# A change to a kernel

A Trainium2 kernel in Tile. Each change is traced through the code before it is run; then its result is given, and at the end why.

## The inputs

From the reference program:

~~~python
D_MODEL = 2048
BATCH = 1
SEQ = 512
DEPTH = 1
N_META = 16
CONV_K = 4
GDN_HEADS = 8
GDN_DK = 128
GDN_DV = 128
GDN_CHUNK = 64
GLA_HEADS = 4
GLA_DK = 128
GLA_DV = 256
GLA_CHUNK = 16
GLA_GATE_RANK = 16
GLA_GATE_NORMALIZER = 16.0
GDN_QK = GDN_HEADS * GDN_DK
GDN_V = GDN_HEADS * GDN_DV
GLA_QK = GLA_HEADS * GLA_DK
GLA_V = GLA_HEADS * GLA_DV
MIX_WIDTH = GDN_V + GLA_V
D_FF = -(-8 * D_MODEL // (3 * 256)) * 256
IN_SPLITS = (2 * GDN_QK + GDN_V, GDN_V, GDN_HEADS, GDN_HEADS, GLA_QK, GLA_QK, GLA_V, GLA_V, GLA_GATE_RANK)
D_IN = sum(IN_SPLITS)
IN_OFFSETS = tuple(int(i) for i in np.cumsum(IN_SPLITS)[:-1])
NORM_EPS = 1e-6
kernel_name = "hybrid_gdn_gla_meta_block"
_first_inputs = setup_inputs
_narrow_inputs = setup_inputs
~~~

The reference program's inputs, by name, type and shape:

~~~text
x: float32 [1, 512, 2048]
meta_tokens: float32 [16, 2048]
attn_norm_w: float32 [1, 2048]
w_in: float32 [1, 2048, 7200]
gdn_conv_w: float32 [1, 4, 3072]
gdn_a_log: float32 [1, 8]
gdn_dt_bias: float32 [1, 8]
gdn_norm_w: float32 [1, 128]
gla_gate_w2: float32 [1, 16, 512]
gla_gate_b: float32 [1, 512]
gla_norm_w: float32 [1, 256]
w_out: float32 [1, 2048, 2048]
ffn_norm_w: float32 [1, 2048]
w_gate: float32 [1, 2048, 5632]
w_up: float32 [1, 2048, 5632]
w_down: float32 [1, 5632, 2048]
final_norm_w: float32 [2048]
~~~

## The kernel

This version passes the check below. Parts that the changes do not touch are left out, as marked.

~~~python
import math
from contextlib import ExitStack
import concourse.bass as bass
import concourse.tile as tile
from concourse import mybir
from concourse.masks import make_identity
from concourse._compat import with_exitstack
F32 = mybir.dt.float32
F32R = mybir.dt.float32r
I32 = mybir.dt.int32
AF = mybir.ActivationFunctionType
ALU = mybir.AluOpType
AX = mybir.AxisListType.X
PSUM = bass.MemoryType.PSUM
DRAM = bass.MemoryType.DRAM
P = 128
D = 2048
KT = D // P
NM = 16
T = 512
NT = T // P
L = NM + T
HL = L // 2
DFF = 5632
# ... lines 25 to 32 left out
RAW = 2
WB = 3
DMA_NS = (500, 3500)
SEM_NS = 200
WARM = 9
ORDER = "q0 k0 a0 v0 q1 k1 v1 q2 k2 v2 q3 k3 v3 Q0 V0 V1 Q1 V2 V3 z0 z1 z2 z3 R0 R1 R2 R3"
ZC = 1
EAGER = 1
LATE = 3
SPARE = 2
LIM = 6500
SP_CONV = 2
SP_GLA = 2
SQ = 1
SG = 1
# ... lines 48 to 54 stand in the diff
class Clock:
    now = 0.0
    last = None
    dma = 0.0
    chain = 0.0
class Paced:
    def __init__(self, eng, clock, fixed, rate):
        self.eng, self.clock, self.fixed, self.rate = eng, clock, fixed, rate
        self.end = 0.0
    def __getattr__(self, name):
        f, ck = getattr(self.eng, name), self.clock
        def issue(*args, **kw):
            out = kw.get("out", args[0] if args else None)
            if name == "dma_start":
                ck.dma = max(ck.dma + DMA_NS[0], ck.chain + DMA_NS[1])
            elif self.rate is None:
                n = math.prod(out.shape[1:])
                cost = n / 2.4 * (1 if kw.get("rhs", out).dtype == F32R else 4) + 4
                ck.now += cost
                ck.chain = max(ck.chain, ck.now) + SEM_NS
            elif hasattr(out, "shape"):
                hop = SEM_NS - 60 if ck.last is not self else 0
                ck.last = self
                self.end = max(self.end, ck.now, ck.chain + hop) + self.fixed + math.prod(out.shape[1:]) / self.rate
                ck.chain = self.end + 60
# ... lines 80 to 86 left out
):
    nc = tc.nc
    clock = Clock()
    V, A, G, PE, SP = (Paced(*a) for a in (
        (nc.vector, clock, 80, 0.96), (nc.scalar, clock, 170, 1.4), (nc.gpsimd, clock, 200, 0.8),
        (nc.tensor, clock, 0, None), (nc.sync, clock, 0, 1.0)))
    mm = PE.matmul
    LN_EXP = "natural_log_exp_and_others"
    def pool(stack, name, **kw):
        return stack.enter_context(tc.tile_pool(name=name, bufs=kw.pop("bufs", 1), **kw))
# ... lines 97 to 99 left out
    psM = pool(ctx, "psM", bufs=4, space=PSUM)
# ... lines 101 to 108 left out
    def pm(name):
        return psM.tile([P, 512], F32, name=name, tag="m")
    live, promised = [0], [0]
    def ta(name, w=L):
        live[0] += 1
        return ar.tile([P, 536], F32, name=name, tag="a")[:, 0:w]
    def tb(name, dt=F32):
        return mx.tile([P, 2, P], dt, name=name, tag="b", bufs=TB)
    def two(ap):
        return ap.rearrange("p (h c) -> p h c", h=2)
# ... lines 119 to 127 stand in the diff
        clock.chain = clock.now
    def step(t):
        clock.chain = clock.now
        clock.dma = 0.0
        t[1] = math.inf
        try:
            t[1] = (next(t[0]) or 0) + max(clock.chain, clock.dma)
        except StopIteration:
            tasks.remove(t)
    def spawn(gen):
        tasks.append([gen, 0])
    def drain():
        while tasks:
            clock.now += 500
            tick()
    def need(ok):
        stop = clock.now + 1e6
        while not ok():
            assert clock.now < stop
            clock.now += 200
            tick()
    hooks = []
    flags = set()
    def until(f):
        while f not in flags:
            yield
    def free(n):
        live[0] -= n
    def room(n, spare):
        while live[0] + n > AR - spare:
            yield
    def room_now(n):
        promised[0] -= n
        need(lambda: live[0] + n <= AR)
    held = {}
    def acquire(tag, n=1):
        while held.get(tag, 0) >= n:
            yield
        held[tag] = held.get(tag, 0) + 1
    def release(tag):
        held[tag] -= 1
    granules = []
    state = {"dma": 0, "split": 0}
    def grow(i):
        while len(granules) <= i and jobs:
            next_job()
    def fetch(i, eng=A):
        grow(i)
        while state["dma"] <= min(i, len(granules) - 1):
            g = granules[state["dma"]]
            pl, tag, n = g.get("place", (None, "raw", RAW))
            g["raw"] = (pl or wp).tile([P, g["kk"], g["cols"]], F32, name="raw", tag=tag, bufs=n)
            for ap, c in g["loads"]:
                eng.dma_start(out=g["raw"][:, :, c:c + ap.shape[-1]], in_=ap)
            state["dma"] += 1
    def split(i):
        grow(i)
        while state["split"] <= min(i, len(granules) - 1):
            fetch(state["split"])
            g = granules[state["split"]]
            state["split"] += 1
            raw = g.pop("raw")
            if "split" in g:
                g["w"] = g["split"](raw)
# ... lines 192 to 195 left out
            A.copy(out=h, in_=raw)
            V.tensor_tensor(out=l, in0=raw, in1=h.bitcast(F32), op=ALU.subtract)
            g["w"] = (h, l)
    def run_granules(a, b):
        for i in range(a, b):
            g = granules[i]
            split(i + WB - 2)
            fetch(i + WB + RAW - 2)
            for n, u in enumerate(g["units"]):
                u(*g["w"])
                clock.chain = clock.now
                if n == (5 if hooks else 0):
                    split(i + WB - 1)
                if hooks:
                    hooks.pop(0)()
                else:
                    tick()
            split(i + WB - 1)
            g.pop("w", None)
            if g["after"]:
                g["after"]()
    A.preload_act_table_set(LN_EXP)
    ident = const.tile([P, P], F32, name="ident")
    make_identity(nc, ident)
    onesR = const.tile([P, P], F32R, name="onesR")
    ones = onesR.bitcast(F32)
    one_c = const.tile([P, 1], F32, name="one_c")
    V.memset(one_c, 1.0)
    V.tensor_copy(out=onesR, in_=one_c.to_broadcast([P, P]))
# ... lines 225 to 232 left out
    mt = [mx.tile([P, 4, 2, P], F32, name="nt", tag="nt", bufs=2).rearrange("p a b c -> p (a b c)") for _ in range(2)]
    A.dma_start(out=rowsA[96:112], in_=attn_w.rearrange("o (r c) -> (o r) c", c=P))
    A.dma_start(out=rowsA[112:128], in_=ffn_w.rearrange("o (r c) -> (o r) c", c=P))
    A.dma_start(out=rowsA[0:96], in_=conv_w.rearrange("o i (t c) -> (o i t) c", c=P))
    for g in range(2):
        A.dma_start(out=mt[g][0:NM], in_=meta[:, 1024 * g:1024 * g + 1024])
# ... lines 239 to 254 left out
    def t_consts():
        G.affine_select(out=tri, in_=ones, pattern=[[1, P]], compare_op=ALU.is_ge, fill=0.0, base=0,
                        channel_multiplier=-1)
        G.tensor_tensor(out=suR, in0=ones, in1=tri, op=ALU.subtract)
# ... lines 259 to 266 left out
        def blocks(dst, step, w):
            n, m = dst.shape[1:]
            G.affine_select(out=dst, in_=ones[:, 0:n * m].rearrange("p (n m) -> p n m", m=m),
                            pattern=[[-step, n], [0, m]], compare_op=ALU.is_ge, fill=0.0, base=0, channel_multiplier=1)
            G.affine_select(out=dst, in_=dst, pattern=[[step, n], [0, m]], compare_op=ALU.is_ge, fill=0.0,
# ... lines 272 to 278 left out
        SP.dma_start(out=rowsB[0:1], in_=gdn_w)
        SP.dma_start(out=rowsB[1:3], in_=gla_w.rearrange("o (r c) -> (o r) c", c=P))
        SP.dma_start(out=rowsB[3:7], in_=gate_b.rearrange("o (r c) -> (o r) c", c=P))
        SP.dma_start(out=alog_b, in_=a_log[0].partition_broadcast(P))
        SP.dma_start(out=dtb_b, in_=dt_bias[0].partition_broadcast(P))
        SP.dma_start(out=idd[0:32, :], in_=ident[0:32, 0:32])
        SP.dma_start(out=idd[32:33, :], in_=ident[64:65, 0:32])
        yield
        cps = pm("cps")
        PE.transpose(out=cps[:, 0:P], in_=rowsB, identity=ident)
        V.tensor_copy(out=colB, in_=cps[:, 0:8])
        flags.add("consts")
    def rstd_of(dst, ssq, n):
        A.activation(out=dst, in_=ssq, func=AF.Ln, bias=eps_c[0:ssq.shape[0]], scale=1.0 / n)
        A.activation(out=dst, in_=dst, func=AF.Exp, scale=-0.5)
    def row_bcast(*jobs):
        for _, cols, dg in jobs:
            n, t = cols.shape
            V.tensor_tensor(out=dg[0:n, 0:t * n].rearrange("p (t n) -> p t n", n=n),
                            in0=ident[0:n, None, 0:n].to_broadcast([n, t, n]),
                            in1=cols.unsqueeze(2).to_broadcast([n, t, n]), op=ALU.mult)
        yield
        for dst, cols, dg in jobs:
            n, t = cols.shape
            ps = pm("rb")
            mm(out=ps[:, 0:t * n], lhsT=ones[0:n, :], rhs=dg[0:n, 0:t * n], start=True, stop=True)
            V.tensor_copy(out=dst, in_=ps[:, 0:t * n])
# ... lines 306 to 311 left out
    ssq = const.tile([P, NT, 4], F32, name="ssq")
    ssm4 = const.tile([NM, 4], F32, name="ssm4")
    ssm = const.tile([NM, 1], F32, name="ssm")
    rs4 = const.tile([P, NT], F32, name="rs4")
    xq = [[ta(f"x{g}_{t}", 512) for t in range(NT)] for g in range(4)]
    def load_x(g):
        for t in range(NT):
            SP.dma_start(out=xq[g][t], in_=xv[:, t, 512 * g:512 * g + 512])
    def n_meta():
        mps = pm("mps")
        for k in range(KT):
            PE.transpose(out=mps[:, NM * k:NM * k + NM], in_=mt[k // 8][0:NM, P * (k % 8):P * (k % 8) + P],
                         identity=ident[0:NM, 0:NM])
        mtmp = flat(tb("mtmp")).rearrange("p (k c) -> p k c", c=NM)
        V.tensor_tensor(out=mtmp, in0=mps[:, 0:256].rearrange("p (k c) -> p k c", c=NM),
                        in1=aw.unsqueeze(2).to_broadcast([P, KT, NM]), op=ALU.mult)
        for i, n in enumerate((nA, nB)):
            A.copy(out=n[0][:, :, 0:NM], in_=mtmp[:, 8 * i:8 * i + 8, :])
            V.tensor_tensor(out=n[1][:, :, 0:NM], in0=mtmp[:, 8 * i:8 * i + 8, :],
                            in1=n[0][:, :, 0:NM].bitcast(F32), op=ALU.subtract)
    n_done = [0]
    def n_tile(k):
        ps = pm("xT")
        for t in range(NT):
            PE.transpose(out=ps[:, P * t:P * t + P], in_=xq[k // 4][t][:, P * (k % 4):P * (k % 4) + P],
                         identity=ident)
        h, l = nk(k)
        A.activation(out=h[:, NM:L], in_=ps, func=AF.Copy, scale=aw[:, k:k + 1])
        V.scalar_tensor_tensor(out=l[:, NM:L], in0=ps, scalar=aw[:, k:k + 1], in1=h[:, NM:L].bitcast(F32),
                               op0=ALU.mult, op1=ALU.subtract)
# ... lines 342 to 345 left out
        A.activation(out=junk(), in_=xq[g][t], func=AF.Square, accum_out=ssq[:, t, g:g + 1])
    def m_sq(g):
        A.activation(out=junk()[0:NM], in_=mt[g // 2][0:NM, 512 * (g % 2):512 * (g % 2) + 512], func=AF.Square,
                     accum_out=ssm4[:, g:g + 1])
    def t_norm():
        V.tensor_reduce(out=rs4, in_=ssq, axis=AX, op=ALU.add)
        V.tensor_reduce(out=ssm, in_=ssm4, axis=AX, op=ALU.add)
        rstd_of(rs4, rs4, D)
        rstd_of(ssm, ssm, D)
        yield
        yield from row_bcast((R1[:, 0:NM], ssm, mx.tile([P, L], F32, name="dg", tag="sg1", bufs=SG)),
                             (R1[:, NM:L], rs4, mx.tile([P, L], F32, name="dg", tag="sq", bufs=SQ)))
        flags.add("R1")
    w_in_v = w_in[0].rearrange("(k p) c -> p k c", p=P)
    def job(loads, evac, full=True, cols=256, mw=P, kk=4, after=None, mid=None, begin=None, hv=None):
# ... lines 361 to 363 left out
        def unit(ct, k, i):
            def f(wh, wl):
                if k == 0:
                    if ct == 0 and begin:
                        begin()
                    bank[ct] = [pd("dn") for _ in hv]
                w_h, w_l = (w[:, i, mw * ct:mw * ct + mw] for w in (wh, wl))
                need(lambda: k < n_done[0])
                n_h, n_l = nk(k)
                for lhs, mov, pi in ((w_h, n_h, 0), (w_h, n_l, 1), (w_l, n_h, 2)):
                    for hi, (a, b) in enumerate(hv):
                        mm(out=bank[ct][hi][0:mw, 0:b - a], lhsT=lhs, rhs=mov[:, a:b],
                           start=(k == 0 and pi == 0), stop=(k == KT - 1 and pi == 2))
                if k == KT - 1:
                    need(lambda: "R1" in flags)
# ... lines 379 to 381 left out
        for g in range(KT // kk):
            granules.append(dict(
                loads=[(w_in_v[:, kk * g:kk * g + kk, c0:c0 + w], c) for c0, w, c in loads], kk=kk, cols=cols,
                units=[unit(ct, kk * g + i, i) for ct in range(nct) for i in range(kk)],
                after=after if g == KT // kk - 1 else mid if g == KT // kk // 2 - 1 else None))
    def r1_evac(dst):
        def ev(ct, ps, a, b):
            V.tensor_tensor(out=dst[ct][:, a:b], in0=ps, in1=R1[0:ps.shape[0], a:b], op=ALU.mult)
# ... lines 390 to 401 left out
    def ab_job():
        hv = [(0, HL), (HL, L)]
        bank = []
        def split_ab(raw):
            w = wp.tile([P, 8, 64], F32R, name="wab", tag="wh", bufs=WB)
            A.copy(out=w[:, :, 0:32], in_=raw)
            V.tensor_tensor(out=w[:, :, 32:64], in0=raw, in1=w[:, :, 0:32].bitcast(F32), op=ALU.subtract)
            return (w,)
        def unit(k):
            def f(w):
                if k == 0:
                    bank.extend(pd("dn") for _ in hv)
                n_h, n_l = nk(k)
                for rows, mov, first in ((32, n_l, False), (64, n_h, False)) if k else ((64, n_h, True), (32, n_l, False)):
                    for ps, (a, b) in zip(bank, hv):
                        mm(out=ps[0:rows, 0:HL], lhsT=w[:, k % 8, 0:rows], rhs=mov[:, a:b], start=first,
                           stop=(k == KT - 1 and rows == 64))
                if k == KT - 1:
                    for ps, (a, b) in zip(bank, hv):
                        V.tensor_tensor(out=abT[:, a:b], in0=ps[0:64, 0:HL], in1=R1[0:64, a:b], op=ALU.mult)
                    spawn(t_ab())
            return f
        for g in range(2):
            granules.append(dict(
                loads=[(w_in_v[:, 8 * g:8 * g + 8, c0:c0 + 16], c) for c0, c in ((O_LO, 0), (O_A, 16))],
                kk=8, cols=32, split=split_ab, units=[unit(8 * g + i) for i in range(8)], after=None))
    def t_ab():
        yield from until("consts")
        V.memset(tokc, 0.0)
        ps = pm("abt")
# ... lines 432 to 435 left out
        V.tensor_copy(out=tokc[0:NM, 0, :], in_=halves[0:NM, 0, 0:32])
        V.tensor_copy(out=tokc[:, 1:NCH, :], in_=halves[:, 1:NCH, 0:32])
        V.tensor_tensor(out=tokc[0:NM, 0, :], in0=tokc[0:NM, 0, :], in1=halves[0:NM, 0, 32:64], op=ALU.add)
        V.tensor_tensor(out=tokc[:, 1:NCH, :], in0=tokc[:, 1:NCH, :], in1=halves[:, 1:NCH, 32:64], op=ALU.add)
        bc = lambda ap: ap[:, None, :].to_broadcast([P, NCH, GH])
        V.tensor_tensor(out=t1, in0=tokc[:, :, 16:24], in1=bc(dtb_b), op=ALU.add)
        yield
        A.activation(out=t2, in_=t1, func=AF.Abs)
        A.activation(out=t2, in_=t2, func=AF.Exp, scale=-1.0)
        A.activation(out=t2, in_=t2, func=AF.Ln, bias=one_c)
        A.activation(out=nea, in_=alog_b, func=AF.Exp)
        A.activation(out=bT, in_=tokc[:, :, 24:32], func=AF.Exp, scale=-1.0)
        yield
        V.scalar_tensor_tensor(out=t1, in0=t1, scalar=0.0, in1=t2, op0=ALU.max, op1=ALU.add)
        V.scalar_tensor_tensor(out=t1, in0=t1, scalar=-1.0, in1=bc(nea), op0=ALU.mult, op1=ALU.mult)
        V.tensor_tensor(out=gT, in0=t1, in1=rowm.unsqueeze(2).to_broadcast([P, NCH, GH]), op=ALU.mult)
        V.tensor_scalar(out=bT, in0=bT, scalar1=1.0, scalar2=None, op0=ALU.add)
        V.reciprocal(out=bT, in_=bT)
        V.tensor_copy(out=gTH, in_=gT)
        V.tensor_tensor(out=gTL, in0=gT, in1=gTH.bitcast(F32), op=ALU.subtract)
        yield
        ps = pm("gc")
        for i, m in enumerate((tri, su, ones)):
            mm(out=ps[:, 40 * i:40 * i + 40], lhsT=m, rhs=flat(gT), start=True, stop=True)
        A.activation(out=exg.rearrange("p i c h -> p (i c h)"), in_=ps[:, 0:120], func=AF.Exp)
        V.tensor_scalar(out=neg_egc, in0=exg[:, 0], scalar1=-1.0, scalar2=None, op0=ALU.mult)
# ... lines 462 to 465 left out
        A.activation(out=dst, in_=src, func=AF.Exp, scale=-1.0)
        A.activation(out=dst, in_=dst, func=AF.Ln, bias=one_c)
        A.activation(out=dst, in_=dst, func=AF.Exp, scale=-1.0)
# ... lines 469 to 473 left out
        V.tensor_tensor(out=t, in0=t, in1=sg, op=ALU.mult)
# ... lines 475 to 479 left out
        A.activation(out=sq, in_=t, func=AF.Square)
        A.copy(out=sH, in_=sq)
        V.tensor_tensor(out=sL, in0=sq, in1=sH.bitcast(F32), op=ALU.subtract)
# ... lines 483 to 504 left out
        A.activation(out=acc, in_=pre[:, o:L], func=AF.Copy, scale=colA[:, t:t + 1])
# ... lines 506 to 639 left out
        SP.dma_start(out=ym, in_=dy[32:34, 0:32].rearrange("x s c -> s x c"))
        yield
        V.transpose(out=flat(xc), in_=flat(yc))
# ... lines 643 to 756 left out
    def t_norm_o(tiles):
        ps = None
        for i, t in enumerate(tiles):
# ... lines 760 to 762 left out
            if i == 0:
                ps = pm("on")
            for pi, sq in enumerate(pair):
                mm(out=ps, lhsT=onesR, rhs=sq, start=(i == 0 and pi == 0), stop=(i == len(tiles) - 1 and pi == 1))
            if i < len(tiles) - 1:
                release("sq")
        rstd_of(rs, ps, P * len(tiles))
# ... lines 770 to 775 left out
    def gate_job(base, j, **kw):
        def begin():
            room_now(2)
            zss[base, j] = [ta("zt", T) for _ in range(2)]
        def ev(ct, ps, a, b):
            V.tensor_tensor(out=zss[base, j][ct], in0=ps, in1=R1[:, a:b], op=ALU.mult)
        kw.setdefault("after", lambda: flags.add(("z", base, j)))
        job([((O_Z if base == 0 else O_LR) + 256 * j, 256, 0)], ev, full=False, begin=begin, **kw)
    def t_gate(base, j):
        yield from until(("z", base, j))
        zs = zss.pop((base, j))
        for z in zs:
            yield from t_silu(z, T)
        for i in range(2):
# ... lines 790 to 792 left out
            SP.dma_start(out=mixd[base + 2 * j + i], in_=om)
            yield
        free(4)
        flags.add(("mix", base, j))
    lqk, lvs = {}, {}
    def gla_qk_job(j):
        def beginq():
            room_now(4)
            lqk[j] = [ta("lq", T) for _ in range(2)], [ta("lk") for _ in range(2)]
# ... lines 802 to 807 left out
        job([(O_LK + 256 * j, 256, 0)], evk, after=lambda: flags.add(("lk", j)))
    def gla_v_job(h):
        def begin():
            room_now(2)
            lvs[h] = [ta("lv") for _ in range(2)]
        def ev(ct, ps, a, b):
            V.tensor_tensor(out=lvs[h][ct][:, a:b], in0=ps, in1=R1[:, a:b], op=ALU.mult)
        job([(O_LV + 256 * h, 256, 0)], ev, begin=begin, after=lambda: flags.add(("lv", h)))
    def t_gla(h):
        yield from until(("lk", h // 2))
        if h > 0:
            yield from until(("levels", h - 1))
# ... lines 820 to 823 left out
        for o in (0, 32):
            SP.dma_start(out=w2h[o:o + NM], in_=w2[0, :, DK * h:DK * h + DK])
# ... lines 826 to 830 left out
        for a, b in ((0, HL), (HL, L)):
            ps = pm("lg")
            mm(out=ps[:, 0:HL], lhsT=w2h, rhs=abT[0:48, a:b], start=True, stop=True)
# ... lines 834 to 836 left out
        A.activation(out=e, in_=e, func=AF.Exp, scale=-1.0)
        A.activation(out=e, in_=e, func=AF.Ln, bias=one_c)
        yield
        V.tensor_tensor(out=F, in0=F, in1=e, op=ALU.subtract)
# ... lines 841 to 844 left out
        ps = pm("sc")
        for c in range(4):
            mm(out=ps[:, P * c:P * c + P], lhsT=kx[:, P * c:P * c + P], rhs=q[:, P * c:P * c + P],
               start=True, stop=True)
        V.tensor_tensor(out=scv, in0=ps.rearrange("p (c x) -> p c x", x=P),
                        in1=ident[:, None, :].to_broadcast([P, 4, P]), op=ALU.mult)
# ... lines 851 to 855 left out
        while s <= 64:
# ... lines 857 to 869 left out
            scored = clock.chain
            Fa, Ga = bv(F[:, lo:L]), bv(Gx[:, lo:L])
            nb = (L - lo) // (2 * s)
            G.tensor_tensor(out=Ga[:, :, 0, :], in0=Ga[:, :, 0, :],
                            in1=Fa[:, :, 1, s - 1:s].to_broadcast([P, nb, s]), op=ALU.add)
            G.tensor_tensor(out=Fa[:, :, 1, :], in0=Fa[:, :, 1, :],
                            in1=Fa[:, :, 0, s - 1:s].to_broadcast([P, nb, s]), op=ALU.add)
            summed, clock.chain = clock.chain, scored
            yield
            ps = pm("sc")
            for c in range(4):
                mm(out=ps[:, 64 * c:64 * c + 64], lhsT=(kx if s == 1 else ks)[:, P * c:P * c + P],
                   rhs=qe[:, 64 * c:64 * c + 64], start=True, stop=True)
            V.copy_predicated(scv.rearrange("p c (n two s) -> p c n two s", two=2, s=s)[:, :, :, 1, :],
                              cv(lm[s])[:, None, :, :].to_broadcast([P, 4, 64 // s, s]).bitcast(I32),
                              ps[:, 0:256].rearrange("p (c n s) -> p c n s", c=4, s=s))
            s *= 2
            clock.chain = max(clock.now, summed)
            yield
        tot = mx.tile([P, 4], F32, name="tot", tag="tot", bufs=2)
        A.activation(out=tot, in_=F[:, NM + P - 1:L:P], func=AF.Exp, scale=1.0 / 16.0)
        A.activation(out=Gx, in_=Gx, func=AF.Exp, scale=1.0 / 16.0)
        A.activation(out=F[:, NM:L], in_=F[:, NM:L], func=AF.Exp, scale=1.0 / 16.0)
        V.tensor_tensor(out=k, in0=k, in1=Gx, op=ALU.mult)
        V.tensor_tensor(out=q, in0=q, in1=F[:, NM:L], op=ALU.mult)
# ... lines 895 to 897 left out
        flags.add(("levels", h))
        yield from until(("lv", h))
        v = lvs.pop(h)
# ... lines 901 to 903 left out
        def by_token(c):
            n, o = CS[c], CO[c]
            pt = pm("lT")
            for i, t in enumerate((k, v[0], v[1])):
                PE.transpose(out=pt[0:n, P * i:P * i + P], in_=t[:, o:o + n], identity=ident)
# ... lines 909 to 915 left out
        for c in range(NCH):
            n, o = CS[c], CO[c]
            kt, vf = tok.pop(c)
            if c > 0:
                po = pm("lo")
                for i in range(2):
                    mm(out=po[:, P * i:P * i + P], lhsT=S[:, P * i:P * i + P], rhs=q[:, o - NM:o - NM + P],
                       start=True, stop=False)
                    mm(out=po[:, P * i:P * i + P], lhsT=vf[:, P * i:P * i + P], rhs=sc[:, o - NM:o - NM + P],
                       start=False, stop=True)
            if c < NCH - 1:
                pu = pm("lu")
                mm(out=pu[:, 0:256], lhsT=kt[0:n, 0:P], rhs=vf[0:n], start=True, stop=True)
# ... lines 929 to 940 left out
        spawn(t_gate(8, h))
    sMA, sH, sMB = ExitStack(), ExitStack(), ExitStack()
    mH, mL = [None] * KT, [None] * KT
    def mix_tile(k, pl, stage):
        h, l = (pl.tile([P, T], F32R, name=f"m{q}{k}") for q in "HL")
        SP.dma_start(out=stage, in_=mixd[k])
        def f():
            A.copy(out=h, in_=stage)
            V.tensor_tensor(out=l, in0=stage, in1=h.bitcast(F32), op=ALU.subtract)
            mH[k], mL[k] = h, l
        return f
    def mix_tiles(ks, pl, stage, done):
        pend = []
        ks = list(ks)
        while ks or pend:
            while ks and len(pend) < 3:
                k = ks.pop(0)
                pend.append((mix_tile(k, pl, stage()), clock.now + DMA_NS[1]))
                clock.dma = 0.0
            f, t = pend.pop(0)
            while clock.now < t:
# ... lines 962 to 965 left out
    def low_done():
# ... lines 967 to 973 left out
        spawn(t_mixA())
    jobs = ORDER.split()
    tiles = dict(q=2, k=2, v=2, a=0, Q=4, V=2, z=2, R=2)
    def next_job():
        gates = [o for o in jobs if o[0] in "zR"]
        ready = [o for o in gates if (("scanned", int(o[1]), ZC) if o[0] == "z" else ("levels", int(o[1]))) in flags]
# ... lines 980 to 982 left out
        elif others and (not ready or live[0] + promised[0] + tiles[others[0][0]] <= AR - SPARE):
# ... lines 984 to 991 left out
        elif o[0] == "a":
            ab_job()
        elif o[0] == "Q":
            gla_qk_job(j)
        elif o[0] == "V":
            gla_v_job(j)
        else:
            gate_job(0 if o[0] == "z" else 8, j, **(dict() if jobs else dict(mid=low_done)))
        if not jobs:
            state["in"] = len(granules)
            granules.extend(rest)
    w_out_v = w_out[0].rearrange("(k p) c -> p k c", p=P)
    hbox = {}
    def tok_major(banks, wv, kbase, ktot, cb, pairs, done, new, used=lambda k: None):
        for g in range(ktot // 2):
            def unit(t, i, g=g):
                def f(wh, wl):
# ... lines 1009 to 1012 left out
                    need(lambda: pairs(k))
                    hi, lo = pairs(k)
                    for pi, (lhs, mov) in enumerate(((hi, wh), (lo, wh), (hi, wl))):
                        mm(out=banks[t], lhsT=lhs[:, ts], rhs=mov[:, i, :],
                           start=(k == 0 and pi == 0), stop=(k == ktot - 1 and pi == 2))
                    if t == NT - 1:
# ... lines 1019 to 1022 left out
            granules.append(dict(
                loads=[(wv[:, kbase + 2 * g:kbase + 2 * g + 2, 512 * cb:512 * cb + 512], 0)], kk=2, cols=512,
                units=[unit(t, i) for t in range(NT) for i in range(2)], after=None))
    places = []
    def place():
        pl, tag = places.pop(0)
        return pl.tile([P, T], F32R, name="pl", tag=tag), (pl, tag)
    def t_places(n):
        while len(places) < n:
# ... lines 1032 to 1034 left out
    ssh = const.tile([P, NT, 4], F32, name="ssh")
    s1c = const.tile([P, NT], F32, name="s1c")
    r2c = const.tile([P, NT], F32, name="r2c")
    R2 = R1[:, 0:T]
    hd = dram.tile([P, NT, D], F32, name="hd", tag="hd", bufs=1)
    def junk2():
        return hbox["st"].tile([P, T], F32, name="jk", tag="jk", bufs=3)
    def wo_done(t, cb, ps):
        need(lambda: ("h", cb) in flags)
        hv = hbox["h"][cb][t]
        V.tensor_tensor(out=hv, in0=hv, in1=ps, op=ALU.add)
        A.activation(out=junk2(), in_=hv, func=AF.Square, accum_out=ssh[:, t, cb:cb + 1])
    def t_h(cb):
        h = hbox["h"][cb] = [hbox["hq"].tile([P, T], F32, name="h", tag=f"h{cb % 2}{t}") for t in range(NT)]
        for t in range(NT):
            A.dma_start(out=h[t], in_=xv[:, t, T * cb:T * cb + T])
            if t % 2:
                yield
        flags.add(("h", cb))
    B = [None] * (KT // 2)
    def t_scale():
        s = s1c
        rstd_of(s, ssh[:, :, 0], T)
        dg = hbox["dg"] = hbox["up"].tile([P, NT, P], F32, name="dgs", tag="dgs")
# ... lines 1059 to 1064 stand in the diff
        yield
        if cb == 0:
            yield from t_scale()
        for j in (2 * cb, 2 * cb + 1):
            bt = hbox["up"].tile([P, 4, 256], F32, name="bt", tag="t4", bufs=2)
            for i in range(2):
                k = 2 * j + i
                ps = pm("hT")
                c = 128 * (k % 4)
                for t in range(NT):
                    mm(out=ps[:, P * t:P * t + P], lhsT=h[t][:, c:c + P], rhs=hbox["dg"][:, t, :], start=True, stop=True)
# ... lines 1076 to 1096 stand in the diff
        if cb >= 2:
            places.extend((hbox["hq"], f"h{cb % 2}{t}") for t in range(NT))
        release("n2")
# ... lines 1100 to 1112 stand in the diff
    n_wo = len(granules)
    w_gate_v = w_gate[0].rearrange("(k p) c -> p k c", p=P)
    w_up_v = w_up[0].rearrange("(k p) c -> p k c", p=P)
    w_dn_v = w_down[0].rearrange("(k p) c -> p k c", p=P)
    KD = DFF // P
    NU = DFF // 128
# ... lines 1119 to 1126 stand in the diff
            f()
    def split_up(raw):
        r = raw.rearrange("p (j q) (m c) -> p j (q m) c", q=2, m=2)
        a21, a11, a22, a12 = (r[:, :, i, :] for i in range(4))
        up = hbox["up"]
        ah = up.tile([P, 2, 3, P], F32R, name="ah", tag="ah", bufs=UB)
        al = up.tile([P, 2, 3, P], F32R, name="al", tag="al", bufs=UB)
        sh = wp.tile([P, 2, 4, P], F32R, name="sh", tag="wh", bufs=WB)
# ... lines 1135 to 1140 stand in the diff
        last_split()
        between()
# ... lines 1143 to 1151 stand in the diff
                + [(sh[:, j, i, :], sl[:, j, i, :]) for i in range(4)] for j in range(2)],
    PRODUCTS = (((5, 5), (2, 1)), ((3, 6), (4, 4)), ((1, 3), (6, 2)), ((0, 0),))
    sgs = {}
    def up_block(n):
        banks = []
        wv, c0 = (w_gate_v, w_up_v)[n % 2], 256 * (n // 2)
        def evac():
            def two_(ps):
                return ps.rearrange("p (a b) -> p a b", a=2)
            if n % 2 == 0:
                need(lambda: "R2" in flags)
                sgs[0] = hbox["up"].tile([P, 4, 256], F32, name="sg", tag="t4", bufs=2)
            cu = sgs[0] if n % 2 == 0 else hbox["up"].tile([P, 4, 256], F32, name="up", tag="t4", bufs=2)
            p1 = hbox["up"].tile([P, 1, 256], F32, name="p1", tag="p1")
# ... lines 1166 to 1168 left out
            V.tensor_tensor(out=cu[:, 0:4:3, :], in0=p1.to_broadcast([P, 2, 256]), in1=two_(ba), op=ALU.add)
            yield
            V.tensor_tensor(out=cu[:, 1:3, :], in0=cu[:, 0:1, :].to_broadcast([P, 2, 256]), in1=two_(bb), op=ALU.add)
# ... lines 1172 to 1176 left out
            if n % 2 == 0:
                V.tensor_tensor(out=cu, in0=cu, in1=R2.unsqueeze(1).to_broadcast([P, 2, T]), op=ALU.mult)
# ... lines 1179 to 1181 left out
            else:
                V.tensor_tensor(out=cu, in0=cu, in1=sgs[0].rearrange("p (m h) c -> p m (h c)", m=2), op=ALU.mult)
                SP.dma_start(out=actd[n - 1:n + 1].rearrange("k p t -> p k t"), in_=cu)
            yield
        def at_end():
            steps = evac()
            late.extend([lambda: next(steps)] * 5)
        for g in range(4):
            def unit(i, b, g=g):
                def f(w):
# ... lines 1192 to 1198 stand in the diff
                        (wh, wl), x_ = w[i][wi], B[j][bi][0]
                        out = banks[b][:, 256 * half:256 * half + 256]
                        for pi, (lhs, mov) in enumerate(((wh, x_[:, 0:256]), (wh, x_[:, 256:512]), (wl, x_[:, 0:256]))):
                            mm(out=out, lhsT=lhs, rhs=mov, start=(j == 0 and half == 0 and pi == 0),
                               stop=(j == KT // 2 - 1 and half == len(PRODUCTS[b]) - 1 and pi == 2))
                    if n == NU - 1 and b == 3:
                        places.extend(p_ for _, p_ in B[j])
                return f
            granules.append(dict(
                loads=[(wv[:, 4 * g:4 * g + 4, c0:c0 + 256], 0)], kk=4, cols=256, split=split_up,
                units=[unit(i, b) for i in range(2) for b in range(4)],
                after=at_end if g == 3 else None))
# ... lines 1211 to 1216 stand in the diff
    ov = out.rearrange("b (t p) d -> p (b t) d", p=P)
# ... lines 1218 to 1224 stand in the diff
        h, fwb = hbox["hf"], hbox["fwb"]
        dn_done(t, cb, ps)
        hv = h[:, t, 512 * cb:512 * cb + 512]
        A.activation(out=junk2(), in_=hv, func=AF.Square, accum_out=ssf[:, t, cb:cb + 1])
        r = rf[:, t:t + 1]
        if cb == 3:
            V.tensor_reduce(out=r, in_=ssf[:, t, :], axis=AX, op=ALU.add)
            rstd_of(r, r, D)
        V.tensor_tensor(out=hv, in0=hv, in1=fwb[:, 512 * cb:512 * cb + 512], op=ALU.mult)
        if cb == 3:
            for c, eng in ((0, V), (1, A), (2, V), (3, A)):
                hv = h[:, t, 512 * c:512 * c + 512]
                if eng is V:
                    V.tensor_scalar(out=hv, in0=hv, scalar1=r, scalar2=None, op0=ALU.mult)
                else:
                    A.activation(out=hv, in_=hv, func=AF.Copy, scale=r)
                SP.dma_start(out=ov[:, t, 512 * c:512 * c + 512], in_=hv)
# ... lines 1242 to 1254 stand in the diff
            yield from t_places(2)
            (h, ph), (l, pl) = place(), place()
            A.copy(out=h, in_=raw)
            V.tensor_tensor(out=l, in0=raw, in1=h.bitcast(F32), op=ALU.subtract)
            dst[key] = h, l, ph, pl
            yield
    kb = [sum(KBLK[:i]) for i in range(len(KBLK) + 1)]
    LK = kb[-2]
    for k0, k1 in zip(kb[:-2], kb[1:-1]):
        def used(k, k0=k0):
            places.extend(acts[k0 + k][2:])
        for cb in range(4):
            tok_major({}, w_dn_v, k0, k1 - k0, cb, lambda k, k0=k0: (k0 + k in acts) and acts[k0 + k][0:2], dn_done,
                      lambda: pd("dwn"), used if cb == 3 else lambda k: None)
    def run_last():
        for t in range(NT):
            ts = slice(P * t, P * t + P)
            for cb in range(4):
                ps = pm("dwn")
                for k in range(LK, KD):
                    wh, wl = lw[k, cb][0:2]
                    hi, lo = acts[k][0:2]
                    for pi, (lhs, mov) in enumerate(((hi, wh), (lo, wh), (hi, wl))):
                        mm(out=ps, lhsT=lhs[:, ts], rhs=mov, start=(k == LK and pi == 0),
                           stop=(k == KD - 1 and pi == 2))
                dn_last(t, cb, ps)
    rest = granules[:]
    granules.clear()
    with tc.manual_schedule():
        load_x(0)
        fetch(0, SP)
        load_x(1)
        fetch(1, SP)
        load_x(2)
        load_x(3)
        warm = pm("warm")
        ones_w = mx.tile([P, L], F32R, name="ones_w", tag="sqH", bufs=SQ)[:, 0:512]
        V.tensor_copy(out=ones_w, in_=one_c.to_broadcast([P, 512]))
        for _ in range(WARM):
            mm(out=warm, lhsT=onesR, rhs=ones_w, start=True, stop=True)
        clock.now = clock.chain = 0.0
        cps = pm("cps")
        PE.transpose(out=cps[:, 0:P], in_=rowsA, identity=ident)
        V.tensor_copy(out=colA, in_=cps[:, 0:P])
# ... lines 1299 to 1304 left out
        squares_left = [lambda g=g, t=t: x_sq(g, t) for g in range(4) for t in range(NT)]
        squares_left[8:8] = [lambda g=g: m_sq(g) for g in range(4)]
        for k in range(4, KT):
            hooks.append(lambda k=k: n_tile(k))
            hooks.append(lambda n=2 if k < 12 else 1: [squares_left.pop(0)() for _ in range(n) if squares_left])
        def start():
            while squares_left:
                squares_left.pop(0)()
            free(16)
            for t in [t_norm(), t_consts()] + [t_pair(j) for j in range(4)]:
                spawn(t)
            tick()
        hooks.append(start)
        for h in range(LH):
            spawn(t_gla(h))
        i = 0
        while jobs or i < state["in"]:
            run_granules(i, i + 1)
            i += 1
        n_in = state["in"]
        run_granules(n_in, n_in + 1)
# ... lines 1326 to 1334 left out
        hbox["up"] = pool(sU, "up")
        hbox["h"] = {}
        for g in up_granules[2::3]:
            g["place"] = (hbox["up"], "raw", 1)
        places.extend((n2p, f"n{i}") for i in range(N2S))
        def t_mixB():
            yield from mix_tiles(range(8, KT), mixB, junk2, lambda: None)
            yield from t_h(0)
            yield 5000
            yield from t_h(1)
        mix_pool = lambda k: hbox["mixA"] if k < 8 else mixB
        spawn(t_mixB())
# ... lines 1347 to 1368 stand in the diff
        drain()
        run_last()
        sH.close()
        sMA.close()
_INS = ['x', 'meta_tokens', 'attn_norm_w', 'w_in', 'gdn_conv_w', 'gdn_a_log', 'gdn_dt_bias', 'gdn_norm_w',
        'gla_gate_w2', 'gla_gate_b', 'gla_norm_w', 'w_out', 'ffn_norm_w', 'w_gate', 'w_up', 'w_down',
        'final_norm_w']
_OUTS = [((1, T, D), 'float32')]
def kernel(**inputs):
# ... lines 1378 to 1384 left out
    for name in _INS:
        a = _np.ascontiguousarray(inputs[name])
        arrays[f"in_{name}_dram"] = a
        args.append(nc.dram_tensor(f"in_{name}_dram", a.shape, _mybir.dt.from_np(a.dtype), kind="ExternalInput").ap())
    for i, (shape, dtype) in enumerate(_OUTS):
        dt = _mybir.dt.from_np(_np.dtype(dtype))
        args.append(nc.dram_tensor(f"out_{i}_dram", shape, dt, kind="ExternalOutput").ap())
# ... lines 1392 to 1396 left out
~~~

## The check

Each version is built for the chip and then run in the instruction-level simulator with its race detector on. The run must end, and the outputs must be finite and agree with the reference within bounds. A version can fail by a data race, a semaphore race, a deadlock, NaN or inf, wrong values, a read of memory that it has not written, or a refusal by the build. The simulator fills memory that was never written with NaN and refuses most reads of bytes that still belong to an earlier tile. Tile gives a tile its slot at its first write; tiles of one tag take their slots in the order in which the code first writes them, while other ready work may be reordered; a deadlock over slots is found when the kernel is built. The race detector takes semaphore waits and drains, with what follows from them, as order. Queue order serves between TensorE's matmuls and transposes, except in the row-tile case below; on another engine it does not order a compute instruction's write after an earlier compute instruction's read, whatever the distance. It also counts as data races, when nothing orders them, two engines on one PSUM bank and 32-partition quadrant, reads included; two matmuls from different row tiles of one tiling mode into one bank and quadrant; and two Pool instructions in which different Q7 cores both read or both write the same 16 partitions, the cores being counted from each operand's start partition. A wait on an engine's compute instruction covers its earlier compute instructions. Most reads of SBUF or PSUM bytes last written under another tensor's name are refused, padding included.

## Change 1, to the kernel above

~~~diff
--- before.py
+++ after.py
@@ -48,7 +48,7 @@
 INV = 2
 PTB = 8
 UB = 3
-N2S = 20
+N2S = 21
 KBLK = (12, 12, 10, 6, 4)
 CS = [NM] + [P] * 4
 CO = [0] + [NM + P * i for i in range(4)]
@@ -119,9 +119,10 @@
     def flat(ap):
         return ap.rearrange("p a b -> p (a b)")
     tasks = []
+    lim = [LIM]
     def tick():
         for t in list(tasks):
-            if max(V.end, A.end) > clock.now + LIM:
+            if max(V.end, A.end) > clock.now + lim[0]:
                 break
             if t[1] <= clock.now:
                 step(t)
@@ -1059,6 +1060,14 @@
         V.tensor_tensor(out=dg, in0=ident[:, None, :].to_broadcast([P, NT, P]),
                         in1=s.unsqueeze(2).to_broadcast([P, NT, P]), op=ALU.mult)
         yield
+    def t_r2():
+        V.tensor_reduce(out=r2c, in_=ssh, axis=AX, op=ALU.add)
+        rstd_of(r2c, r2c, D)
+        V.reciprocal(out=s1c, in_=s1c)
+        V.tensor_tensor(out=r2c, in0=r2c, in1=s1c, op=ALU.mult)
+        yield
+        yield from row_bcast((R2, r2c, junk2()))
+        flags.add("R2")
     def t_n2(cb):
         h = hbox["h"][cb]
         yield from acquire("n2")
@@ -1076,21 +1085,32 @@
                 A.activation(out=bt[:, 2 * i:2 * i + 2, :], in_=ps, func=AF.Copy, scale=fw[:, k:k + 1])
             b12, b11, b22, b21 = (bt[:, i, :] for i in range(4))
             yield
+            if j == KT // 2 - 1:
+                flags.add("hT")
             rt = hbox["up"].tile([P, 4, 256], F32, name="rt", tag="t4", bufs=2)
             q, r1, r2, r3 = (rt[:, i, :] for i in range(4))
-            V.tensor_tensor(out=r1, in0=b11, in1=b12, op=ALU.subtract)
-            V.tensor_tensor(out=r2, in0=b22, in1=r1, op=ALU.subtract)
-            V.tensor_tensor(out=q, in0=b21, in1=r2, op=ALU.subtract)
-            V.scalar_tensor_tensor(out=r3, in0=b22, scalar=-1.0, in1=b12, op0=ALU.mult, op1=ALU.subtract)
             yield from t_places(7)
             pl = [place() for _ in range(7)]
-            todo = list(zip(pl, (b11, b21, b22, q, r1, r2, r3)))
-            for part in (todo[:3], todo[3:]):
-                for (p_, _), src in part:
+            tiles_ = dict(zip(("b11", "b21", "b22", "q", "r1", "r2", "r3"), zip(pl, (b11, b21, b22, q, r1, r2, r3))))
+            def high(*names):
+                for n in names:
+                    (p_, _), src = tiles_[n]
                     A.copy(out=p_[:, 0:256], in_=src)
-                for (p_, _), src in part:
+            def low(*names):
+                for n in names:
+                    (p_, _), src = tiles_[n]
                     V.tensor_tensor(out=p_[:, 256:512], in0=src, in1=p_[:, 0:256].bitcast(F32), op=ALU.subtract)
-                yield
+            high("b11", "b21", "b22")
+            V.tensor_tensor(out=r1, in0=b11, in1=b12, op=ALU.subtract)
+            V.scalar_tensor_tensor(out=r3, in0=b22, scalar=-1.0, in1=b12, op0=ALU.mult, op1=ALU.subtract)
+            V.tensor_tensor(out=r2, in0=b22, in1=r1, op=ALU.subtract)
+            high("r1", "r3", "r2")
+            low("b11")
+            V.tensor_tensor(out=q, in0=b21, in1=r2, op=ALU.subtract)
+            high("q")
+            low("b21", "b22", "r1", "r3", "r2", "q")
+            clock.chain = max(V.end, A.end)
+            yield
             B[j] = pl
         for t in range(NT):
             SP.dma_start(out=hd[:, t, T * cb:T * cb + T], in_=h[t])
@@ -1100,13 +1120,7 @@
         if cb < 2:
             yield from t_h(cb + 2)
         if cb == 3:
-            V.tensor_reduce(out=r2c, in_=ssh, axis=AX, op=ALU.add)
-            rstd_of(r2c, r2c, D)
-            V.reciprocal(out=s1c, in_=s1c)
-            V.tensor_tensor(out=r2c, in0=r2c, in1=s1c, op=ALU.mult)
-            yield
-            yield from row_bcast((R2, r2c, junk2()))
-            flags.add("R2")
+            yield from t_r2()
     for cb in range(4):
         tok_major({}, w_out_v, 0, KT, cb, lambda k: mH[k] and (mH[k], mL[k]), wo_done, lambda: pd("wo"),
                   wo_used if cb == 3 else lambda k: None)
@@ -1119,8 +1133,10 @@
     actd = dram.tile([KD, P, T], F32, name="actd", tag="actd", bufs=1)
     late = []
     def between():
+        clock.chain = clock.now
         if late:
             late.pop(0)()
+            clock.chain = clock.now
     def last_split():
         f = hbox.pop("split", None)
         if f:
@@ -1135,6 +1151,7 @@
         sl = wp.tile([P, 2, 4, P], F32R, name="sl", tag="wl", bufs=WB)
         s = up.tile([P, 2, 4, P], F32, name="us", tag="us", bufs=2)
         A.copy(out=ah, in_=r[:, :, 1:4, :])
+        clock.chain = clock.now
         V.tensor_tensor(out=s[:, :, 0:2, :], in0=r[:, :, 1:3, :], in1=r[:, :, 0:1, :].to_broadcast([P, 2, 2, P]),
                         op=ALU.subtract)
         between()
@@ -1143,9 +1160,12 @@
         V.tensor_tensor(out=s[:, :, 2, :], in0=s[:, :, 1, :], in1=a11, op=ALU.add)
         between()
         V.tensor_tensor(out=s[:, :, 3, :], in0=a12, in1=s[:, :, 2, :], op=ALU.subtract)
+        clock.chain = clock.now
         A.copy(out=sh, in_=s)
+        clock.chain = clock.now
         def low():
             V.tensor_tensor(out=al, in0=r[:, :, 1:4, :], in1=ah.bitcast(F32), op=ALU.subtract)
+            clock.chain = clock.now
             V.tensor_tensor(out=sl, in0=s, in1=sh.bitcast(F32), op=ALU.subtract)
         hbox["split"] = low
         return [[(ah[:, j, i, :], al[:, j, i, :]) for i in range(3)]
@@ -1192,7 +1212,7 @@
                     j = 2 * g + i
                     if j == 0:
                         if n == 1 and b == 0:
-                            need(lambda: "R2" in flags)
+                            need(lambda: "hT" in flags)
                         banks.append((pd if n % 2 == 0 else pm)("ub"))
                     need(lambda: B[j])
                     for half, (wi, bi) in enumerate(PRODUCTS[b]):
@@ -1211,6 +1231,8 @@
     for n in range(NU):
         up_block(n)
     up_granules = granules[n_wo:]
+    up_granules[0:8] = [up_granules[i] for i in (0, 1, 2, 4, 5, 6, 3, 7)]
+    granules[n_wo:] = up_granules
     n_up = len(granules)
     ssf = const.tile([P, NT, 4], F32, name="ssf")
     rf = const.tile([P, NT], F32, name="rf")
@@ -1218,7 +1240,7 @@
     acts = {}
     lw = {}
     def dn_done(t, cb, ps):
-        need(lambda: "h" in flags)
+        need(lambda: ("hf", cb) in flags)
         hv = hbox["hf"][:, t, 512 * cb:512 * cb + 512]
         V.scalar_tensor_tensor(out=hv, in0=ps, scalar=r2c[:, t:t + 1], in1=hv, op0=ALU.mult, op1=ALU.add)
     def dn_last(t, cb, ps):
@@ -1242,13 +1264,18 @@
     def t_stream(what):
         pend = []
         what = list(what)
+        def load(eng):
+            src, dst, key = what.pop(0)
+            raw = junk2()
+            eng.dma_start(out=raw, in_=src)
+            pend.append((raw, dst, key, clock.now + DMA_NS[1]))
+            clock.dma = 0.0
+        for _ in range(3):
+            load(SP)
+        yield from until("up")
         while what or pend:
             while what and len(pend) < 3:
-                src, dst, key = what.pop(0)
-                raw = junk2()
-                A.dma_start(out=raw, in_=src)
-                pend.append((raw, dst, key, clock.now + DMA_NS[1]))
-                clock.dma = 0.0
+                load(A)
             raw, dst, key, t = pend.pop(0)
             while clock.now < t:
                 yield
@@ -1347,22 +1374,30 @@
         for cb in range(4):
             run_granules(n_in + max(1, 8 * cb), n_in + 8 * cb + 8)
             spawn(t_n2(cb))
+        lim[0] = 4 * LIM
         run_granules(n_in + n_wo, n_in + n_up - 4)
-        spawn(t_stream([(actd[k], acts, k) for k in range(LK)]
-                       + [(actd[k], acts, k) for k in range(LK, KD)]
+        spawn(t_stream([(actd[k], acts, k) for k in range(KD)]
                        + [(w_dn_v[:, k, 512 * cb:512 * cb + 512], lw, (k, cb)) for cb in range(4) for k in range(LK, KD)]))
-        run_granules(n_in + n_up - 4, n_in + n_up)
+        tick()
+        run_granules(n_in + n_up - 4, n_in + n_up - 2)
+        flags.add("up")
+        run_granules(n_in + n_up - 2, n_in + n_up)
         while late:
             late.pop(0)()
         sU.close()
+        lim[0] = LIM
         dp = pool(sH, "dp")
         h = hbox["hf"] = dp.tile([P, NT, D], F32, name="hf")
         fwb = hbox["fwb"] = dp.tile([P, D], F32, name="fwb")
         def t_hf():
+            while len(acts) < KBLK[0]:
+                yield
             for cb in range(4):
-                A.dma_start(out=h[:, :, 512 * cb:512 * cb + 512], in_=hd[:, :, 512 * cb:512 * cb + 512])
-                yield
-            flags.add("h")
+                for t in range(NT):
+                    A.dma_start(out=h[:, t, 512 * cb:512 * cb + 512], in_=hd[:, t, 512 * cb:512 * cb + 512])
+                    yield
+                flags.add(("hf", cb))
+                yield 5000
             A.dma_start(out=fwb, in_=final_w.partition_broadcast(P))
         spawn(t_hf())
         run_granules(n_in + n_up, len(granules))
~~~

### Trace

1. The hunks in order.
 - `N2S` 20 -> 21: one more `n{i}` place, a [P,512] F32R tile (2 KiB per partition).
 - `lim[0]` replaces `LIM` in `tick`: record order only.
 - `t_r2`: the block that makes `r2c`, `R2` and the flag "R2". It uses `junk2()` and, through `row_bcast`, one `pm("rb")` bank.
 - `t_n2`: sets the flag "hT" at j == 7; reorders the splits of the seven B operands over tags `t4` and the places.
 - `if cb == 3` now calls `t_r2`.
 - `between`, `split_up`, `low`: `clock.chain` resets.
 - Unit gate: for n == 1, b == 0 the wait is on "hT" instead of "R2"; the banks are `pm("ub")`.
 - `up_granules[0:8]` is permuted to 0,1,2,4,5,6,3,7.
 - `dn_done` waits for `("hf", cb)`; `t_stream` starts three loads on SP and waits for "up"; `lim` is raised and restored; `t_hf` loads per token tile and sets one flag per column block.

2. B operands. r1 = b11 - b12, r3 = -b22 - b12 and r2 = b22 - r1 are recorded before `high("r1", "r3", "r2")`. q = b21 - r2 is recorded before `high("q")`. Each `low` name has had its `high`: b11, b21, b22 first, then r1, r3, r2, then q. All seven get both halves, and `B[j] = pl` keeps the order b11,b21,b22,q,r1,r2,r3. The rt tile is first written by r1, after the reads of the t4 tiles before `bt` are recorded. This closes.

3. Places. Eight j take 56. The supply is 21, plus two per k from `wo_used` if that left-out body returns mH/mL places (32), plus 4 from cb 2 before j = 6. That is 57 by j = 7, enough. The extra tile is 2 KiB, and the full total cannot be formed from the printed lines.

4. Permutation of granules. Positions 0 to 2 are n=0, j=0..5. Positions 3 to 5 are n=1, j=0..5. Position 6 is n=0, j=6,7 and position 7 is n=1, j=6,7. Each block still meets j=0 first and j=7 last, so start and stop flags stay right. n=0 uses `pd` banks, n=1 `pm` banks. The `place` assignment is made on the permuted list by position, so it keeps its spacing.

5. Evacuation of n=0. `at_end` for n=0 now fires after position 6. Position 8 starts n=2, which reuses the pd banks. Would the evacuation reads be recorded in time? At position 7 one `split` of granule 9 calls `between` about three times, so three of the five steps are recorded before unit 0 of n=2. After that unit another split pops the rest. Only unit 0 of n=2 is exposed, and which steps read the banks is partly in left-out lines (1166 to 1168 and 1172 to 1176). Nothing is concluded from this place.

6. Banks of n=1. `psM` has `bufs=4`, and `pm` puts every name on tag "m". Each of the units b = 0..3 at j = 0 does `banks.append((pd if n % 2 == 0 else pm)("ub"))` and writes it with matmuls. After position 3's first four units all four "m" slots belong to n=1, until `evac` of n=1 reads them. That evac is queued only after position 7.

7. Who else needs an "m" slot in that span? `t_n2(3)` uses `pm("hT")`. The flag "hT" is added after the second hT of j = 7 and its activation are recorded, so these are covered. Then comes `t_r2`: `row_bcast((R2, r2c, junk2()))` does `ps = pm("rb")` and a matmul into it. The old gate, `need(lambda: "R2" in flags)`, covered this one, since R2 is flagged after `row_bcast`. The new gate does not.

8. If "rb" is recorded after the fourth ub, what happens? It needs the slot of one of n=1's banks, free only after n=1's evacuation reads. The `rb` matmul stands on the TensorE queue before the remaining n=1 matmuls (at the latest before those of position 7). The evacuation needs those matmuls, and they are behind `rb`. The kernel's `with tc.manual_schedule():` keeps this written order, and the Trainium skill's page on the tensor engine has matmuls start and complete in program order, with only weight loads pulled ahead. So `rb` waits for the evac, the evac for later matmuls, and these for `rb`: a cycle. In addition n=0's evac needs "R2" at trace time, so `rb` is necessarily recorded before n=1's evac: the order cannot swap to the safe side after the fourth ub.

9. Could "rb" be recorded before n=1's fourth bank? After "hT" is set, t_n2(3) still has the split of j = 7: eleven V operations of 256 columns at 80 + 256/0.96 = 347 ns, about 3.8 us, and seven A copies of 353 ns. Then `clock.chain = max(V.end, A.end)` and a yield. After that come the reduce, two activations, reciprocal, multiply, a yield, the row_bcast multiply and another yield. That is at least 6 us from "hT" to "rb".
 The first four n=1 units take (2+2+2+1)*3 matmuls of 256 columns, about 111 ns each, 2.3 us. If the gate blocks at all, or opens shortly before, all four banks are taken before "rb".

10. Does the gate come early relative to t_n2(3)? t_n2(3) is spawned after output projection block 3. Positions 0 to 2 last about 3 * 2 * 2.3 = 14 us on the clock, if nothing blocks. t_n2(3) must do j = 6 in full: two hT groups of four fp32 matmuls (217 ns each) with 536 ns activations and yields, then the roughly 4 to 7 us split. It then does the hT groups of j = 7, its split, and the R2 chain. Without any contention that is about 20 us or more. V and A are also shared with `split_up`, several microseconds per granule. So "hT" falls near 13 us and "rb" well past 20 us, against 14 to 16 us for the four ub banks. Exact yields inside left-out lines do not shorten the V work.

11. Correction check on step 8: might `rb` use another pool? `row_bcast` prints `ps = pm("rb")`, and `pm` is `psM.tile(..., tag="m")`. No other slot exists.

12. Remaining places. `t_r2` reads `ssh`, whose columns are all written by `wo_done` before t_n2(3) is spawned. `s1c` is written in cb 0. In t_stream the first three `load(SP)` calls read actd[0..2], written by early blocks through the tracked DRAM tile. Three `junk2` tiles fill `jk` until "up" is flagged; `t_r2`'s own junk2 is long recorded, as R2 was needed by the first evac. `t_hf` waits for 12 acts, which the places freed at n == NU - 1, b == 3 feed. `dn_done` for cb waits for its own flag, set after the four loads. `fwb` is loaded after that and read only in `dn_last`, after `drain()`. These close.

13. Weighing. Operand values, places and the hidden-state loads hold up. The loosened gate leaves `pm("rb")` to be allocated while n=1 holds all four banks of tag "m", and the clock estimate puts it there by a margin of several microseconds. A slot cycle found when the kernel is built is the expected first failure. The doubt left is the trace-time clock, since part of the scheduling code is left out.

Verdict before the run: it deadlocks (chance of passing: 20 in 100).

### Result

The version deadlocked.

~~~text
DeadlockException: Deadlock detected!
Tile rb_11189 (needed by I-11190, InstMatmult from kernel.py::80) is waiting for a slot of tag 'm' of pool 'psM' (bufs=4); all of that tag's slots are held by ub_10937, ub_10956, ub_10963, ub_10970.
If the tiles on a line above must be live at the same time, raise bufs= for their tag or give some of them another tag.
  line 1427, in kernel: with _tile.TileContext(nc) as tc:
~~~

## Trying a fix

Steps 6 to 9 of the trace found this. The message's four holders, `ub_10937` to `ub_10970`, are the banks of n=1, and `rb_11189` is the tile of `pm("rb")`. A repair can record "rb" before the fourth n=1 bank, while keeping the early start at "hT".

~~~diff
--- before.py
+++ after.py
@@ -1214,4 +1214,6 @@
                         if n == 1 and b == 0:
                             need(lambda: "hT" in flags)
+                        if n == 1 and b == 3:
+                            need(lambda: "R2" in flags)
                         banks.append((pd if n % 2 == 0 else pm)("ub"))
                     need(lambda: B[j])
~~~

Units b = 0 to 2 hold three "m" slots, so "rb" gets the fourth, and its copy into `R2` frees it before unit b = 3 takes it. The chain to "R2" needs no later n=1 matmul, and its places were needed by the old gate too. Risks that the first fault may have hidden are the space for the place added by `N2S`, the late evacuation of n=0, and the changed streams. They look smaller than the chance that the run passes. Chance of passing: 79 in 100.

The patched version passed the check.

The run confirms that waiting for "R2" at b = 3 cures the cycle for the check; the patched version was not run on a chip. The start of n=1 at "hT" stays for three units; b = 3 and all after it wait, which gives up part of the overlap. Recording the R2 chain before the flag "hT" would be another place, since beside constants it reads only `ssh` and `s1c` of the tiles computed earlier and no n=1 bank is taken by then. No run tested the other hunks alone.

## Why change 1 failed

The deciding rule is that a tile's slot must become free without work that has to wait for that tile's own instruction; here the later n=1 matmuls wait for it because they stand behind it on the same queue. It comes from the check's account of slots, together with the written order that `with tc.manual_schedule():` keeps for the matmuls on TensorE. Before the change, `need(lambda: "R2" in flags)` protected these lines, because the flag is set only after the copy out of the "rb" bank is recorded.

On a chip. The build stops while the instructions are being ordered, so no program exists and nothing reaches a chip.

The trace in hindsight. Steps 6 to 8 decided it, with the shared tag, the count of four and the loosened gate.

Step 8 is false in "at the latest before those of position 7": `u(*g["w"])` precedes the split whose `between` pops the first evacuation step of n=0, so n=1's unit j=6, b=0 can come before `rb`. The remaining j=6 units and j=7 still follow, so the cycle stands.

Steps 9 and 10 recount correctly in their operations (11 on V, 21 matmuls), but placing "hT" near 13 us is an estimate. The result settles only the order: `rb` came after the fourth `ub`. Step 3 rests on the left-out body of `wo_used`; the patched version, which keeps `N2S` at 21, met no shortage of places.

To carry over. When a gate before a block that takes every slot of a PSUM tag is moved to an earlier flag, list every tile of that tag still written between the new flag and the old one. Each must be written before the block's last slot is taken, or the read that frees its slot must not need work that waits for that tile's own write.
